# A change to a kernel

A Trainium2 kernel in raw Bass. Each change is traced through the code before it is run; then its result is given, and at the end why.

## The inputs

From the reference program:

~~~python
D_MODEL = 1024
BATCH = 1
SEQ = 256
DEPTH = 1
MEM_LEN = 256
W_A = D_MODEL
A_CONV = 3
W_B = D_MODEL
B_CONV = 31
X_HEADS = 4
X_HEAD_DIM = D_MODEL // X_HEADS
W_X = X_HEADS * X_HEAD_DIM
N_BRANCH = 3
N_IN = 3 * W_A + 2 * W_B + W_X + N_BRANCH * D_MODEL
SPLITS = [W_A, 2 * W_A, 3 * W_A, 3 * W_A + 2 * W_B, 3 * W_A + 2 * W_B + W_X]
N_GROUPS = 4
EXPERTS_PER_GROUP = 8
N_EXPERTS = N_GROUPS * EXPERTS_PER_GROUP
TOP_K_IN_GROUP = 2
D_FF_EXPERT = D_MODEL // 2
EPS = 1e-6
kernel_name = "hybrid_gated_conv_xattn_hmoe"
_drawn_inputs = setup_inputs
def setup_inputs(seed: int = 0) -> dict:
    key = jax.random.key(seed)
    ks = jax.random.split(key, 26)
    f32 = jnp.float32
    nrm = lambda k, shape, scale: jax.random.normal(k, shape, f32) * scale
    L, D = DEPTH, D_MODEL
    return {
        "x": nrm(ks[0], (BATCH, SEQ, D), 1.0),
        "mem": nrm(ks[1], (BATCH, MEM_LEN, D), 1.0),
        "mix_norm_g": 1.0 + nrm(ks[2], (L, D), 0.02),
        "mem_norm_g": 1.0 + nrm(ks[3], (L, D), 0.02),
        "w_in": nrm(ks[4], (L, D, N_IN), D ** -0.5),
        "b_gate": nrm(ks[5], (L, N_BRANCH * D), 0.02),
        "conv_a_w": nrm(ks[6], (L, A_CONV, W_A), A_CONV ** -0.5),
        "w_out_a": nrm(ks[7], (L, W_A, D), W_A ** -0.5),
        "b_glu": nrm(ks[8], (L, 2 * W_B), 0.02),
        "conv_b_w": nrm(ks[9], (L, B_CONV, W_B), B_CONV ** -0.5),
        "conv_b_b": nrm(ks[10], (L, W_B), 0.02),
        "ln_b_g": 1.0 + nrm(ks[11], (L, W_B), 0.02),
        "ln_b_b": nrm(ks[12], (L, W_B), 0.02),
        "w_out_b": nrm(ks[13], (L, W_B, D), W_B ** -0.5),
        "b_out_b": nrm(ks[14], (L, D), 0.02),
        "w_kv": nrm(ks[15], (L, D, 2 * W_X), D ** -0.5),
        "w_out_x": nrm(ks[16], (L, W_X, D), W_X ** -0.5),
        "w_o": nrm(ks[17], (L, D, D), D ** -0.5),
        "ffn_norm_g": 1.0 + nrm(ks[18], (L, D), 0.02),
        "w_group": nrm(ks[19], (L, D, N_GROUPS), D ** -0.5),
        "b_group": nrm(ks[20], (L, N_GROUPS), 0.01),
        "w_router": nrm(ks[21], (L, D, N_EXPERTS), D ** -0.5),
        "b_router": nrm(ks[22], (L, N_EXPERTS), 0.01),
        "w_gate_up": nrm(ks[23], (L, N_EXPERTS, D, 2 * D_FF_EXPERT), D ** -0.5),
        "w_down": nrm(ks[24], (L, N_EXPERTS, D_FF_EXPERT, D), D_FF_EXPERT ** -0.5),
        "final_norm_g": 1.0 + nrm(ks[25], (D,), 0.02),
    }
def setup_inputs(seed=0):
    import zlib
    import numpy as np
    out = dict(_drawn_inputs(seed))
    spreads = {}
    factors = {'mem_norm_g': 8.0,
     'b_gate': 5.542,
     'b_glu': 2.888,
     'conv_b_b': 2.955,
     'ln_b_g': 28.153,
     'ln_b_b': 24.594,
     'b_out_b': 19.254,
     'b_group': 50.04,
     'b_router': 36.1,
     'final_norm_g': 7.851,
     'ffn_norm_g': 6.869}
    for name, (base, spread) in spreads.items():
        noise = np.random.default_rng([zlib.crc32(name.encode()), seed]).standard_normal(out[name].shape)
        drawn = base * np.exp(spread * noise) if base else spread * noise
        out[name] = jnp.asarray(drawn.astype(out[name].dtype))
    for name, factor in factors.items():
        out[name] = (out[name] * factor).astype(out[name].dtype)
    return out
~~~

## The kernel

This version passes the check below. Parts that the changes do not touch are left out, as marked.

~~~python
import concourse.bass as bass
from concourse import mybir
from contextlib import ExitStack
D = 1024
T = 256
P = 128
KT = D // P
TT = T // P
HEADS = 4
HEAD_DIM = D // HEADS
TAPS_A = 3
TAPS_B = 31
GROUPS = 4
EPG = 8
E = GROUPS * EPG
FF = 512
EPS = 1e-6
SLOTS = 64
MAX_ROUNDS = T // SLOTS
PAIRS = E // 2
TURNS = PAIRS // 2
# ... lines 22 to 31 left out
PAD_E = 6
# ... lines 33 to 45 left out
for _name, _n in (("ident", P), ("ones", P), ("before", P), ("fold", SLOTS), ("slot_row", P)):
# ... lines 47 to 70 left out
i32 = mybir.dt.int32
# ... lines 72 to 74 left out
def hybrid_moe_kernel(nc, x, mem, w_dense, w_experts, w_route, cols, rows, consts, out):
    ctx = ExitStack()
    with ctx:
        base = (nc.sbuf_base + 63) // 64 * 64
        def at(name, offset, shape, dt=f32):
            return nc.alloc_sbuf_tensor_at(name, [P] + shape, dt, offset=base + offset)
# ... lines 81 to 95 left out
        xeT = at("xeT", A0, [2, KT, 2, 2 * SLOTS], r32)
# ... lines 97 to 99 left out
        x2 = at("x2", B0, [TT, D])
        gate = at("gate", B0 + 8 * KB, [KT, T])
        zT = at("zT", B0 + 8 * KB, [KT, T])
        conv = at("conv", B0 + 16 * KB, [KT, T])
        x_again = at("x_again", B0 + 16 * KB, [TT, D])
        lo_last = at("lo_last", B0 + 8 * KB, [HALF], r32)
        hi_last = at("hi_last", B0 + 16 * KB, [HALF], r32)
        u_sb = at("u_sb", B0 + 24 * KB, [KT, T])
        x_sb = at("x_sb", B0 + 24 * KB, [TT, D])
        z_sb = at("z_sb", B0 + 24 * KB, [TT, D])
        hT = at("hT", B0, [4, 2, 2 * SLOTS], r32)
        y_hi = at("y_hi", B0 + 4 * KB, [D], r32)
        y_lo = [at("y_lo0", A0 + 28 * KB, [FF], r32), at("y_lo1", B0 + 30 * KB, [FF], r32)]
        last_hT = at("last_hT", A0, [4, 2, 2 * SLOTS], r32)
        last_y = at("last_y", A0 + 8 * KB, [2, D], r32)
        gu_sb = at("gu_sb", B0 + 24 * KB, [2 * FF])
        silu_sb = at("silu_sb", B0 + 28 * KB, [4, 2, SLOTS])
        h_sb = silu_sb
        x3 = at("x3", B0 + 24 * KB, [TT, D])
        S0 = B0 + 32 * KB
        pick2 = at("pick2", S0, [2, TT, 3 * SLOTS], bf16)
        ident_bf = at("ident_bf", S0 + 2 * KB, [P], bf16)
        fold2 = at("fold2", S0 + 2 * KB + 256, [2, SLOTS])
        put_parts = at("put_parts", S0 + 2 * KB + 768, [2, PUT_AT + T], r32)
        put = put_parts[:, :, PUT_AT:PUT_AT + T]
        route = at("route", S0 + 2 * KB + 256, [704])
        minus_ident = at("minus_ident", S0 + KB + 512, [P], r32)
        part = at("part", S0, [2, T])
        fill_bf = at("fill_bf", S0, [512], bf16)
        square_out = at("square_out", S0, [512])
        ln_mean = at("ln_mean", S0 + 2 * KB, [T])
        ln_rstd = at("ln_rstd", S0 + 3 * KB, [T])
        S1 = S0 + 5 * KB
        cst = at("cst", S1, [N_CST])
        S2 = S1 + (4 * N_CST + 63) // 64 * 64
        col = at("col", S2, [N_COLS])
        S3 = S2 + (4 * N_COLS + 63) // 64 * 64
        route_w = at("route_w", S3, [(KT + 1) * (GROUPS + E)])
# ... lines 138 to 150 stand in the diff
        ps = ctx.enter_context(nc.psum_tensor("ps", [P, 8, 512], f32))
        def c_(name):
            return cst[:, CST[name][0]:CST[name][1]]
        ident, ones, before, fold = c_("ident"), c_("ones"), c_("before"), c_("fold")
        def vec(name, c, k=0):
            a = COL[name] + k * KT + c
            return col[:, a:a + 1]
        def sem(name):
            return ctx.enter_context(nc.semaphore(name))
        first_quarter_loaded, second_quarter_loaded, third_half_loaded = map(
            sem, ("first_quarter_loaded", "second_quarter_loaded", "third_half_loaded"))
        first_quarter_lo = sem("first_quarter_lo")
        raw_loaded = [sem(f"raw_loaded{s}") for s in range(RAW)]
        hi_made, lo_made, half_used = sem("hi_made"), sem("lo_made"), sem("half_used")
        bank_free = [sem(f"bank_free{b}") for b in range(RING)]
        mem_loaded, cst_loaded, col_loaded = map(sem, ("mem_loaded", "cst_loaded", "col_loaded"))
        wr_loaded, ffn_loaded, final_loaded, xagain_loaded = map(sem, ("wr_loaded", "ffn_loaded", "final_loaded", "xagain_loaded"))
        fill_ready = sem("fill_ready")
        x_tile_loaded = [sem("x_tile0_loaded"), sem("x_tile1_loaded")]
        sumsq, meansq, root, scaled, xT_turned, x_hi, x_lo = map(sem, ("sumsq", "meansq", "root", "scaled", "xT_turned", "x_hi", "x_lo"))
        memT_turned, mem_hi, mem_lo = map(sem, ("memT_turned", "mem_hi", "mem_lo"))
        glu_value, glu_gate, u_ready = map(sem, ("glu_value", "glu_gate", "u_ready"))
        a_value, a_cv, a_prod, a_hi, a_lo = map(sem, ("a_value", "a_cv", "a_prod", "a_hi", "a_lo"))
        gate_made, merged_a, merged_x, merged_all, merged_hi, merged_lo = map(
            sem, ("gate_made", "merged_a", "merged_x", "merged_all", "merged_hi", "merged_lo"))
        q_made, k_made, v_made = map(sem, ("q_made", "k_made", "v_made"))
        scored, score_max, exps, prob_made, probs_turned, probsT_made, attended, att_hi, att_lo = map(
            sem, ("scored", "score_max", "exps", "prob_made", "probs_turned", "probsT_made", "attended", "att_hi", "att_lo"))
        conv_step, ln_sum, ln_centred, ln_square, ln_sumsq, ln_var, ln_root, ln_scaled, b_silu, b_hi, b_lo = map(
            sem, ("conv_step", "ln_sum", "ln_centred", "ln_square", "ln_sumsq", "ln_var", "ln_root", "ln_scaled", "b_silu", "b_hi", "b_lo"))
        x2_made, z_made, z_part0, z_rest, z_part1, z_part2, zT_turned, zT_made, logits_done = map(
            sem, ("x2_made", "z_made", "z_part0", "z_rest", "z_part1", "z_part2", "zT_turned", "zT_made", "logits_done"))
        route_for_exp, route_exp, member_made, ranked, rank_made = map(
            sem, ("route_for_exp", "route_exp", "member_made", "ranked", "rank_made"))
        pads_set = sem("pads_set")
        loops_made, comb_made = sem("loops_made"), sem("comb_made")
        most_counted = sem("most_counted")
        first_again = sem("first_again")
        pick_made, put_made, gathered, xeT_hi, xeT_made = map(sem, ("pick_made", "put_made", "gathered", "xeT_hi", "xeT_made"))
        gate_out, up_out, slotted, slot_sums_made = map(sem, ("gate_out", "up_out", "slotted", "slot_sums_made"))
# ... lines 191 to 198 stand in the diff
        last_hi, last_lo, last_down, weighed, last_rstd, out1_made = map(
            sem, ("last_hi", "last_lo", "last_down", "weighed", "last_rstd", "out1_made"))
        ident_made, w_o_done, inverses, pool_chain = map(sem, ("ident_made", "w_o_done", "inverses", "pool_chain"))
        dve_chain, warm_ready, warm_used = map(sem, ("dve_chain", "warm_ready", "warm_used"))
        ln_mean_made, ln_rstd_made, conv_summed, squares_summed = map(
            sem, ("ln_mean_made", "ln_rstd_made", "conv_summed", "squares_summed"))
        X2_BANK = (6, 0, 1, 0)
        LOGIT_BANK = (7, 6)
        Y = [ps[:, b, :] for b in range(4)]
        G0, G1 = ps[:, 4, :], ps[:, 5, :]
        DN = [ps[:, 6, :], ps[:, 7, :]]
        def sums(t):
            return ps[:, 2 * t:2 * t + 2, :].rearrange("p a b -> p (a b)")
        def raw_slot(u):
            return (u + 2) % RAW_DENSE, u // RAW_DENSE
        RAW_BASE = [0] * RAW
        for u in range(N_UNITS):
            RAW_BASE[raw_slot(u)[0]] += 1
        def expert_slot(m):
            return (m + 4) % RAW
        def raw_flat(slot, h):
            return raw[:, slot, h * HALF:(h + 1) * HALF]
        def raw_half(slot, h):
            return raw_flat(slot, h).rearrange("p (a b) -> p a b", b=T)
        def conv_half(buf, N):
            return buf[:, N % CONV, :].rearrange("p (a b) -> p a b", b=T)
        def expert_half(buf, N):
            fourth = hi_last if buf is hi else lo_last
            return fourth[:, :] if N % (CONV + 1) == CONV else buf[:, N % (CONV + 1), :]
        NL = GROUPS + E
        R, route_at = {}, 0
        for name, n in (("logit", ROUTE_COLS), ("g_top", TOP), ("e_top", TOP), ("g_left", GROUPS + PAD_G),
                        ("e_left", PAD_E + E), ("g_off", GROUPS), ("p_g", 0), ("w1", 0),
                        ("g_exp", GROUPS), ("below", E), ("diff", 0), ("member", E), ("weights", E),
                        ("columns", 3 * PAIRS)):
            size = TT * max(n, 1)
            if name == "below":
                to_exp = route[:, route_at:route_at + TT * (E + 1)]
# ... lines 237 to 242 left out
        def gathered_view():
            return ps[:, 6:8, :].rearrange("p a (c x s) -> p (a c) x s", x=2, s=SLOTS)
        FIRST_GATHER = ((0, 2, 4), (2, 4, 6), (4, 8, 7))
        def first_gathered_view(piece):
            c0, c1, bank = FIRST_GATHER[piece]
            return ps[:, bank, 0:(c1 - c0) * 2 * SLOTS].rearrange("p (c x s) -> p c x s", x=2, s=SLOTS)
        block = ctx.enter_context(nc.Block())
        @block.sync
        def _(sp):
# ... lines 252 to 273 left out
            def load(slot, parity, j, q):
                sp.dma_start(raw[:, slot, :].rearrange("p (a n) -> p a n", a=1), experts[parity, q, :, bass.ds(j, 1), :])\
# ... lines 276 to 293 left out
            with sp.Fori(1, TURNS) as j:
                turn_loads(j, j, j - 1)
            sp.wait_ge(loops_made, 1)
            last_turn = nc.sync.value_load(loops[0:1, 0:1], min_val=TURNS - 1, max_val=MAX_ROUNDS * TURNS - 1)
            with sp.If(last_turn > TURNS - 1):
                with sp.Fori(TURNS, last_turn + 1) as j:
                    turn_loads(j, j % TURNS, (j + (TURNS - 1)) % TURNS)
            for q in (4, 5):
                sp.wait_ge(lo_made, 2 * STEP * last_turn + lo_of(q + 6))
                load(expert_slot(q + 6), 1, TURNS - 1, q)
# ... lines 304 to 310 left out
        @block.gpsimd
        def _(pool):
            for i in range(4):
                pool.wait_ge(glu_value, i + 1)
                pool.wait_ge(glu_gate, i + 1)
                nc.gpsimd.tensor_tensor(u_sb[:, 2 * i:2 * i + 2, :], u_sb[:, 2 * i:2 * i + 2, :],
                                        gate[:, 2 * i:2 * i + 2, :], ALU.mult).then_inc(u_ready, 1)
            pool_steps = [0]
            def pool_link(ins):
                pool_steps[0] += 1
                ins.then_inc(pool_chain, 1)
                pool.wait_ge(pool_chain, pool_steps[0])
            pool.wait_ge(ln_scaled, 2)
            nc.gpsimd.memset(R["logit"], ABOVE).then_inc(pads_set, 1)
            w1, p_g, member, weights, columns = R["w1"], R["p_g"], R["member"], R["weights"], R["columns"]
            rstd_t = stat[:, 20:22]
            pool.wait_ge(member_made, 1)
            scales = columns[:, :, PAIRS:3 * PAIRS]
            nc.gpsimd.tensor_tensor(scales, member, wide(rstd_t, E), ALU.mult)
            pool.wait_ge(inverses, 1)
            pool_link(nc.gpsimd.tensor_tensor(p_g, p_g, rstd_t, ALU.mult))
            pool.wait_ge(route_exp, 2)
            pool_link(nc.gpsimd.tensor_tensor(weights, R["below"], member, ALU.mult))
            total = columns[:, :, 0:PAIRS]
            pool_link(nc.gpsimd.tensor_tensor(total, weights[:, :, 0:PAIRS], weights[:, :, PAIRS:E], ALU.add))
            pool.wait_ge(inverses, 2)
            pool_link(nc.gpsimd.tensor_tensor(w1, w1, p_g, ALU.mult))
            pool_link(nc.gpsimd.tensor_tensor(total, total, wide(w1, PAIRS), ALU.mult))
            values = columns.rearrange("p t (v q) -> p t v q", v=3)
            parts = comb[:, :, :, :].rearrange("p t q (v k) -> p t v q k", v=3)
            for k in range(2):
                pool_link(nc.gpsimd.tensor_copy(parts[:, :, :, :, k], values))
                pool_link(nc.gpsimd.tensor_tensor(values, values, parts[:, :, :, :, k], ALU.subtract))
            nc.gpsimd.tensor_copy(parts[:, :, :, :, 2], values).then_inc(comb_made, 1)
            most, more_turns, further = stat[:, 12:13], stat[:, 13:14], stat[:, 14:15]
            pool.wait_ge(most_counted, 1)
            pool_link(nc.gpsimd.tensor_scalar(more_turns, most, float(SLOTS), float(TURNS), ALU.is_gt, ALU.mult))
# ... lines 348 to 359 stand in the diff
            return name, 2 * g + n % 2
        @block.scalar
        def _(act):
            def make_hi(N, slot, loaded, h):
                if N == 2:
                    act.wait_ge(third_half_loaded, 16)
                else:
                    act.wait_ge(raw_loaded[slot], loaded)
                if N >= CONV:
                    act.wait_ge(half_used, N - (CONV - 1))
                return nc.scalar.activation(conv_half(hi, N), raw_half(slot, h), ACT.Copy)
            def dense_hi(N):
                if N < DENSE:
                    slot, before_ = raw_slot(N // 2)
                    make_hi(N, slot, 16 * (before_ + 1), N % 2).then_inc(hi_made, 1)
                else:
                    m = (N - DENSE) // 2
                    slot = expert_slot(m)
                    make_hi(N, slot, 16 * (RAW_BASE[slot] + 1 + m // RAW), N % 2).then_inc(hi_made, 1)
            act.wait_ge(warm_ready, 1)
            nc.scalar.activation(stat[:, 23:24], stat[:, 23:24], ACT.Sqrt).then_inc(warm_used, 1)
            for t in range(TT):
                act.wait_ge(x_tile_loaded[t], 16)
                nc.scalar.activation(conv[:, 4 * t:4 * t + 4, :].rearrange("p a b -> p (a b)"), x_sb[:, t, :],
                                     ACT.Square, accum_out=stat[:, t:t + 1]).then_inc(sumsq, 1)
                act.wait_ge(meansq, t + 1)
                nc.scalar.activation(stat[:, 6 + t:7 + t], stat[:, 4 + t:5 + t], ACT.Sqrt).then_inc(root, 1)
            act.wait_ge(col_loaded, 16)
            for c in range(KT):
                act.wait_ge(xT_turned, c // 2 + 1)
                nc.scalar.activation(inA[:, 0, c, :], ps[:, 4 + c // 2, (c % 2) * T:(c % 2 + 1) * T], ACT.Copy,
                                     scale=vec("mix_g", c)).then_inc(x_hi, 1)
            act.wait_ge(hi_made, 2)
            dense_hi(1)
            dense_hi(2)
            def mem_squares():
                act.wait_ge(mem_loaded, 16)
# ... lines 397 to 441 left out
            def expert_xeT(i, par):
                act.wait_ge(gathered, i)
                nc.scalar.activation(xeT[:, par, :, :, 0:SLOTS], gathered_view(), ACT.Copy).then_inc(xeT_hi, 1)
# ... lines 445 to 465 left out
            def rank_constants():
                nc.scalar.activation(before_bf[:, :], before, ACT.Copy)
                nc.scalar.activation(ones_bf[:, :], ones, ACT.Copy).then_inc(rank_consts, 1)
# ... lines 469 to 485 left out
            for n in range(DENSE):
                name, q4 = stage_of(n)
                bank, b = ps[:, n % RING, :], n % RING
                two = slice(2 * q4, 2 * q4 + 2)
# ... lines 490 to 493 left out
                if name in ("glu_value", "glu_gate"):
# ... lines 495 to 501 left out
                    act.sem_inc(glu_value if name == "glu_value" else glu_gate, 1)
                elif name in ("gate0", "gate1", "gate2"):
# ... lines 504 to 514 left out
                    act.sem_inc(gate_made, 1)
                elif name in ("a_value", "q", "k"):
# ... lines 517 to 519 left out
                    act.sem_inc(bank_free[b], 1)
# ... lines 521 to 523 left out
                elif name == "v" and n % 2 == 1:
# ... lines 525 to 531 left out
                    act.sem_inc(v_made, 1)
# ... lines 533 to 566 left out
            for piece, (c0, c1, _) in enumerate(FIRST_GATHER):
                act.wait_ge(first_gathered, piece + 1)
                nc.scalar.activation(xeT[:, 0, c0:c1, :, 0:SLOTS], first_gathered_view(piece), ACT.Copy).then_inc(first_xeT_hi, 1)
            act.wait_ge(x2_made, 4)
            expert_hi(0, 0, 3)
            def first_slots_again(i, par):
                act.wait_ge(pick_made, i + 1)
                nc.scalar.activation(pick2[:, par, :, 2 * SLOTS:3 * SLOTS], pick2[:, par, :, 0:SLOTS],
# ... lines 575 to 582 left out
            def hT_hi(count, hT=hT):
                act.wait_ge(h_made, count)
                nc.scalar.activation(hT[:, :, :, 0:SLOTS], h_sb[:, :, :, :], ACT.Copy).then_inc(h_hi, 1)
# ... lines 586 to 590 left out
            def step(j, r, turn_before=None):
# ... lines 592 to 626 left out
                act.wait_ge(slotted, i + 1)
# ... lines 628 to 654 left out
            act.wait_ge(loops_made, 1)
            last_turn = nc.scalar.value_load(loops[0:1, 0:1], min_val=TURNS - 1, max_val=MAX_ROUNDS * TURNS - 1)
            turn_before = nc.scalar.value_load(loops[0:1, 1:2], min_val=TURNS - 2, max_val=MAX_ROUNDS * TURNS - 2)
            with act.Fori(1, last_turn) as j:
# ... lines 659 to 696 left out
        def _(dve):
            chain = [0]
            def link(ins):
                chain[0] += 1
                ins.then_inc(dve_chain, 1)
# ... lines 702 to 712 left out
            def rstd(sums, mean, rooted, r):
                roots[0] += 1
                nc.vector.tensor_scalar(stat[:, mean:mean + 2], stat[:, sums:sums + 2], 1.0 / D, EPS,
                                        ALU.mult, ALU.add).then_inc(meansq, 1)
# ... lines 717 to 720 left out
            for t in range(TT):
                dve.wait_ge(sumsq, t + 1)
                roots[0] += 1
                nc.vector.tensor_scalar(stat[:, 4 + t:5 + t], stat[:, t:t + 1], 1.0 / D, EPS,
                                        ALU.mult, ALU.add).then_inc(meansq, 1)
                dve.wait_ge(root, roots[0])
                link(nc.vector.reciprocal(stat[:, 20 + t:21 + t], stat[:, 6 + t:7 + t]))
                nc.vector.tensor_scalar(x_sb[:, t, :], x_sb[:, t, :], stat[:, 20 + t:21 + t], None,
                                        ALU.mult).then_inc(scaled, 1)
            first_raw = raw_half(raw_slot(0)[0], 0)
            for quarter, ks in enumerate((slice(0, KT // 2), slice(KT // 2, KT))):
# ... lines 732 to 738 left out
            for c in range(KT):
                dve.wait_ge(x_hi, c // 2 * 2 + 2)
                nc.vector.scalar_tensor_tensor(inA[:, 1, c, :], ps[:, 4 + c // 2, (c % 2) * T:(c % 2 + 1) * T],
                                               vec("mix_g", c), inA[:, 0, c, :].bitcast(f32), ALU.mult,
                                               ALU.subtract).then_inc(x_lo, 1)
            dense_lo(1)
            def mem_scale():
# ... lines 746 to 748 left out
                for t in range(TT):
                    nc.vector.tensor_scalar(mem_sb[:, t, :], mem_sb[:, t, :], stat[:, 22 + t:23 + t], None,
                                            ALU.mult).then_inc(scaled, 1)
            def mem_parts(pair_):
                for c in (2 * pair_, 2 * pair_ + 1):
                    dve.wait_ge(mem_hi, 2 * pair_ + 2)
                    nc.vector.scalar_tensor_tensor(inB[:, 1, c, :], ps[:, 6 + pair_ % 2, (c % 2) * T:(c % 2 + 1) * T],
                                                   vec("mem_g", c), inB[:, 0, c, :].bitcast(f32), ALU.mult,
                                                   ALU.subtract).then_inc(mem_lo, 1)
            def softmax_max(h):
# ... lines 759 to 764 left out
                nc.vector.tensor_scalar(m, m, HEAD_DIM ** -0.5, None, ALU.mult).then_inc(score_max, 1)
            def softmax_norm(h):
# ... lines 767 to 769 left out
                for t in range(TT):
                    nc.vector.tensor_scalar(probs[:, h, t, :], probs[:, h, t, :], stat[:, s + t:s + t + 1], None,
                                            ALU.mult).then_inc(prob_made, 1)
# ... lines 773 to 779 left out
            def conv_taps(count):
                for s in range(conv_done[0], min(conv_done[0] + count, TAPS_B * KT)):
                    shift, c = s // KT, s % KT
                    w = vec("conv_b", c, TAPS_B - 1 - shift)
                    if shift == 0:
                        dve.wait_ge(u_ready, c // 2 + 1)
                        nc.vector.tensor_scalar(conv[:, c, :], u_sb[:, c, :], w, vec("conv_b_b", c), ALU.mult,
                                                ALU.add).then_inc(conv_step, 1)
                    else:
                        dve.wait_ge(conv_step, s - KT + 1)
                        nc.vector.scalar_tensor_tensor(conv[:, c, shift:T], u_sb[:, c, 0:T - shift], w,
                                                       conv[:, c, shift:T], ALU.mult, ALU.add).then_inc(conv_step, 1)
# ... lines 792 to 796 left out
            def conv_sum():
                dve.wait_ge(conv_step, TAPS_B * KT)
                nc.vector.tensor_reduce(ln_rstd[:, :], over_tiles(conv[:, :, :]), AX.X, ALU.add).then_inc(conv_summed, 1)
            def square_sum():
                dve.wait_ge(ln_square, 2)
                dve.wait_ge(ln_centred, 2)
                nc.vector.tensor_reduce(ln_mean[:, :], over_tiles(u_sb[:, :, :]), AX.X, ALU.add).then_inc(squares_summed, 1)
            def ln_centre():
                dve.wait_ge(ln_sum, 1)
                nc.vector.tensor_scalar(ln_mean[:, :], ps[:, 6, 0:T], 1.0 / D, None, ALU.mult).then_inc(ln_mean_made, 1)
# ... lines 807 to 810 left out
            def ln_variance():
                dve.wait_ge(ln_sumsq, 1)
                nc.vector.tensor_scalar(ln_rstd[:, :], ps[:, 7, 0:T], 1.0 / D, EPS, ALU.mult, ALU.add).then_inc(ln_var, 1)
            def ln_scale():
# ... lines 815 to 818 left out
                for h in range(2):
                    nc.vector.tensor_tensor(conv[:, 4 * h:4 * h + 4, :], conv[:, 4 * h:4 * h + 4, :],
                                            all_channels(ln_mean[:, :]), ALU.mult).then_inc(ln_scaled, 1)
# ... lines 822 to 825 left out
            def z_scaled(g, t):
                dve.wait_ge(ffn_loaded, 16)
                dve.wait_ge(x2_made, 2 * g + t + 1)
                half_row = slice(g * 512, (g + 1) * 512)
                nc.vector.tensor_tensor(z_sb[:, t, half_row], x2[:, t, half_row], ffn_row[:, half_row], ALU.mult).then_inc(z_made, 1)
            def z_remainder(g, t):
                dve.wait_ge(z_made, 2 * g + t + 1)
                dve.wait_ge(z_part0, 2 * g + t + 1)
                half_row = slice(g * 512, (g + 1) * 512)
                nc.vector.tensor_tensor(z_sb[:, t, half_row], z_sb[:, t, half_row], z_parts[:, 0, t, half_row],
                                        ALU.subtract).then_inc(z_rest, 1)
            def z_third(g, t):
                dve.wait_ge(z_rest, 2 * g + t + 1)
                dve.wait_ge(z_part1, 2 * g + t + 1)
                half_row = slice(g * 512, (g + 1) * 512)
# ... lines 841 to 857 left out
            for n in range(DENSE):
# ... lines 859 to 862 left out
                two = slice(2 * q4, 2 * q4 + 2)
                if name in ("a_c", "a_b", "out_a", "out_x", "out_b"):
                    dve.wait_ge(half_used, n + 1)
                if name == "a_c":
                    dve.wait_ge(a_value, q4 + 1)
                    nc.vector.tensor_tensor(a_mid[:, two, :], bank2, a_mid[:, two, :], ALU.mult).then_inc(bank_free[b], 1)
                    dve.wait_ge(bank_free[b], n // RING + 1)
                    dve.wait_ge(u_ready, 4)
                    for c in (2 * q4, 2 * q4 + 1):
                        nc.vector.tensor_scalar(gate[:, c, :], a_mid[:, c, :], vec("conv_a", c, TAPS_A - 1), None,
                                                ALU.mult).then_inc(a_cv, 1)
                    for shift in range(1, TAPS_A):
                        for c in (2 * q4, 2 * q4 + 1):
                            dve.wait_ge(a_cv, 2 * TAPS_A * q4 + 2 * (shift - 1) + c % 2 + 1)
                            nc.vector.scalar_tensor_tensor(gate[:, c, shift:T], a_mid[:, c, 0:T - shift],
                                                           vec("conv_a", c, TAPS_A - 1 - shift),
                                                           gate[:, c, shift:T], ALU.mult, ALU.add).then_inc(a_cv, 1)
                elif name == "a_b":
                    dve.wait_ge(a_cv, 2 * TAPS_A * (q4 + 1))
                    nc.vector.tensor_tensor(gate[:, two, :], bank2, gate[:, two, :], ALU.mult).then_inc(a_prod, 1)
                    dve.wait_ge(a_prod, q4 + 1)
                    dve.sem_inc(bank_free[b], 1)
                elif name == "out_a":
                    dve.wait_ge(gate_made, q4 + 1)
                    nc.vector.tensor_tensor(merged[:, two, :], bank2, gate[:, two, :], ALU.mult).then_inc(merged_a, 1)
                    dve.wait_ge(merged_a, q4 + 1)
                    dve.sem_inc(bank_free[b], 1)
                elif name == "out_x":
                    dve.wait_ge(gate_made, 4 + q4 + 1)
                    link(nc.vector.tensor_tensor(part[:, :, :], bank2, gate[:, two, :], ALU.mult))
                    dve.sem_inc(bank_free[b], 1)
                    nc.vector.tensor_tensor(merged[:, two, :], merged[:, two, :], part[:, :, :], ALU.add).then_inc(merged_x, 1)
                    dve.wait_ge(merged_x, q4 + 1)
                elif name == "out_b":
                    dve.wait_ge(gate_made, 8 + q4 + 1)
                    for k in range(2):
                        c = 2 * q4 + k
                        link(nc.vector.scalar_tensor_tensor(part[:, k, :], bank2[:, k, :], vec("b_out", c),
                                                            gate[:, c, :], ALU.add, ALU.mult))
                    dve.sem_inc(bank_free[b], 1)
                    nc.vector.tensor_tensor(merged[:, two, :], merged[:, two, :], part[:, :, :], ALU.add).then_inc(merged_all, 1)
                elif name == "w_o" and n % 2 == 1:
# ... lines 905 to 907 left out
                    for t in range(TT):
# ... lines 909 to 919 left out
                        nc.vector.tensor_tensor(x2[:, t, 512 * g:512 * g + 512], ps[:, (n - 1 + t) % RING, :],
                                                x_again[:, t, 512 * g:512 * g + 512], ALU.add).then_inc(x2_made, 1)
# ... lines 922 to 951 left out
            link(nc.vector.tensor_reduce(stat[:, 8:10], stat[:, 0:4].rearrange("p (t g) -> p t g", g=2), AX.X, ALU.add))
            roots[0] += 1
            nc.vector.tensor_scalar(stat[:, 4:6], stat[:, 8:10], 1.0 / D, EPS, ALU.mult, ALU.add).then_inc(meansq, 1)
# ... lines 955 to 960 left out
            e_cols, g_cols = slice(PAD_E, PAD_E + E), slice(PAD_E + E, PAD_E + E + GROUPS)
# ... lines 962 to 970 left out
            for t in range(TT):
                ins = nc.vector.scalar_tensor_tensor(logit[:, t, PAD_E:PAD_E + NL], ps[:, LOGIT_BANK[t], 0:NL],
                                                     stat[:, 20 + t:21 + t], br, ALU.mult, ALU.add)
            link(ins)
            largest(g_top, slice(PAD_E + E, ROUTE_COLS))
            link(take_out(g_left, g_top, slice(PAD_E + E, ROUTE_COLS)))
            nc.vector.tensor_tensor(g_exp, logit[:, :, g_cols], g_top[:, :, PAD_G:TOP].to_broadcast([P, TT, GROUPS]),
                                    ALU.subtract).then_inc(route_for_exp, 1)
            link(nc.vector.tensor_scalar(g_off, g_left[:, :, 0:GROUPS], TAKEN, -BIG, ALU.not_equal, ALU.mult))
            for t in range(TT):
                by_group = logit[:, t, e_cols].rearrange("p (g e) -> p g e", e=EPG)
                ins = nc.vector.tensor_tensor(by_group, by_group,
                                              g_off[:, t, :].rearrange("p (g o) -> p g o", o=1).to_broadcast([P, GROUPS, EPG]),
                                              ALU.add)
            link(ins)
            largest(e_top, slice(0, PAD_E + E))
            link(take_out(e_left, e_top, slice(0, PAD_E + E)))
            link(nc.vector.tensor_scalar(member, e_left[:, :, e_cols], TAKEN, None, ALU.is_equal))
            nc.vector.tensor_tensor(either_bf[:, :, :], member[:, :, 0:PAIRS], member[:, :, PAIRS:E], ALU.add).then_inc(member_made, 1)
# ... lines 990 to 993 left out
            def xeT_lo(i, par):
                dve.wait_ge(xeT_hi, i)
                nc.vector.tensor_tensor(xeT[:, par, :, :, SLOTS:2 * SLOTS], gathered_view(),
                                        xeT[:, par, :, :, 0:SLOTS].bitcast(f32), ALU.subtract).then_inc(xeT_made, 1)
            def make_pick(par, q):
                slots = c_("slot_row")[:, 0:SLOTS].rearrange("p (t x s) -> p t x s", t=1, x=1).to_broadcast([P, TT, 2, SLOTS])
                of_slot = rank_tab[:, :, q, :].rearrange("p t o (x c) -> p t (o x) c", c=1).to_broadcast([P, TT, 2, SLOTS])
                both = pick2[:, par, :, 0:2 * SLOTS].rearrange("p t (x s) -> p t x s", s=SLOTS)
                nc.vector.tensor_tensor(both, slots, of_slot, ALU.is_equal).then_inc(pick_made, 1)
            dve.wait_ge(route_exp, 1)
            link(nc.vector.tensor_reduce(p_g, g_exp, AX.X, ALU.add))
            nc.vector.reciprocal(p_g, p_g).then_inc(inverses, 1)
            dve.wait_ge(ranked, 1)
            rk = ps[:, 5, 0:2 * PAIRS].rearrange("p (t e) -> p t e", e=PAIRS)
            for x, of in enumerate((member[:, :, 0:PAIRS], member[:, :, PAIRS:E])):
                ins = nc.vector.scalar_tensor_tensor(rank_tab[:, :, 0:PAIRS, x], rk, 1.0, of, ALU.add, ALU.mult)
            ins.then_inc(rank_made, 1)
            dve.wait_ge(rank_made, 1)
            make_pick(0, slice(0, 1))
            dve.wait_ge(route_exp, 2)
            link(nc.vector.tensor_scalar(w1, diff, 1.0, None, ALU.add))
# ... lines 1015 to 1017 left out
            def first_xeT_lo(piece):
                c0, c1, _ = FIRST_GATHER[piece]
                dve.wait_ge(first_xeT_hi, piece + 1)
                nc.vector.tensor_tensor(xeT[:, 0, c0:c1, :, SLOTS:2 * SLOTS], first_gathered_view(piece),
                                        xeT[:, 0, c0:c1, :, 0:SLOTS].bitcast(f32), ALU.subtract).then_inc(first_xeT_made, 1)
            first_xeT_lo(0)
            first_xeT_lo(1)
            make_pick(1, slice(1, 2))
            nc.vector.tensor_reduce(stat[:, 12:13], ps[:, 5, 2 * PAIRS:3 * PAIRS], AX.X, ALU.max).then_inc(most_counted, 1)
# ... lines 1027 to 1029 left out
            def last_expert_lo(k):
                m, N0 = (2 * STEP - 4 + k) // 2, DENSE + 2 * STEP - 4 + k
                dve.wait_ge(hi_made, 2 * STEP * last_turn + (N0 + 2))
                for kt, made in enumerate((last_lo_top, lo_made)):
                    rows_ = slice(kt * D, (kt + 1) * D)
                    nc.vector.tensor_tensor(expert_half(lo, N0)[:, rows_], raw_flat(expert_slot(m), k % 2)[:, rows_],
                                            expert_half(hi, N0)[:, rows_].bitcast(f32), ALU.subtract).then_inc(made, 1)
            def slot_weights(i, par):
                dve.wait_ge(put_made, i + 1)
                nc.vector.tensor_reduce(slot_sums[:, par, :],
                                        put_parts[:, par, 0:WEIGHT_COLS].bitcast(f32).rearrange("p (v k) -> p v k", k=3),
                                        AX.X, ALU.add).then_inc(slot_sums_made, 1)
            def hT_lo(count, hT=hT):
                dve.wait_ge(h_made, count)
                dve.wait_ge(h_hi, count)
                nc.vector.tensor_tensor(hT[:, :, :, SLOTS:2 * SLOTS], h_sb[:, :, :, :], hT[:, :, :, 0:SLOTS].bitcast(f32),
                                        ALU.subtract).then_inc(h_lo, 1)
            def y_out_lo(g, bank, done):
                nc.vector.tensor_tensor(y_lo[g][:, :], bank, y_hi[:, g * 512:(g + 1) * 512].bitcast(f32),
                                        ALU.subtract).then_inc(done, 1)
            def step(j, r, last_turn_=False):
                first = isinstance(j, int)
                last_pair = last_turn_ and r == 1
                i = 2 * j + r
                start = first and i == 0
                at_half = 0 if start else STEP * r - 4
                def more(*halves):
                    for k in halves:
                        expert_lo(j, at_half, k)
                if start:
                    more(4, 5, 6, 7)
                else:
                    more(2, 3)
                    more(4, 5, 6, 7, 8)
                if not last_pair:
                    xeT_lo(i + 1, (r + 1) % 2)
                slot_weights(i, r)
                if start:
                    more(8)
                else:
                    hT_lo(i)
                more(9)
                if last_pair:
# ... lines 1073 to 1081 stand in the diff
                dve.wait_ge(up_folded, i + 1)
                if not start:
                    dve.wait_ge(h_lo, i)
                up = G1[:, 0:4 * SLOTS].rearrange("p (f o s) -> p f o s", o=1, s=SLOTS).to_broadcast([P, 4, 2, SLOTS])
                nc.vector.tensor_tensor(h_sb[:, :, :, :], silu_sb[:, :, :, :], up, ALU.mult).then_inc(h_made, 1)
                if last_pair:
                    more(11)
# ... lines 1089 to 1095 stand in the diff
                step(j, 0)
                step(j, 1)
            step(last_turn, 0, True)
            step(last_turn, 1, True)
            for k in range(4):
                last_expert_lo(k)
            for g in range(2):
                dve.wait_ge(last_hi, g + 1)
                half_row = slice(g * 512, (g + 1) * 512)
                nc.vector.tensor_tensor(last_y[:, 1, half_row], (G0, G1)[g], last_y[:, 0, half_row].bitcast(f32),
                                        ALU.subtract).then_inc(last_lo, 1)
            dve.wait_ge(final_loaded, 16)
            def weigh(t, g):
                half_row = slice(g * 512, (g + 1) * 512)
                dve.wait_ge(sumsq3, 2 * t + g + 1)
                nc.vector.tensor_tensor(x3[:, t, half_row], Y[2 * t + g], raw[:, 0, half_row], ALU.mult).then_inc(weighed, 1)
            def mean_square(t):
                dve.wait_ge(sumsq3, 2 * t + 2)
                link(nc.vector.tensor_reduce(stat[:, 8 + t:9 + t], stat[:, 2 * t:2 * t + 2], AX.X, ALU.add))
                nc.vector.tensor_scalar(stat[:, 4 + t:5 + t], stat[:, 8 + t:9 + t], 1.0 / D, EPS, ALU.mult, ALU.add).then_inc(meansq, 1)
            def last_inverse(t):
                dve.wait_ge(root, 5 + t)
                nc.vector.reciprocal(stat[:, 20 + t:21 + t], stat[:, 6 + t:7 + t]).then_inc(last_rstd, 1)
                dve.wait_ge(last_rstd, t + 1)
            weigh(0, 0)
            mean_square(0)
            weigh(0, 1)
            last_inverse(0)
            weigh(1, 0)
            mean_square(1)
            dve.wait_ge(weighed, 2)
            nc.vector.tensor_scalar(x3[:, 0, 512:D], x3[:, 0, 512:D], stat[:, 20:21], None, ALU.mult).then_inc(out_made, 1)
            last_inverse(1)
            nc.vector.scalar_tensor_tensor(x3[:, 1, 512:D], Y[3], stat[:, 21:22], raw[:, 0, 512:D], ALU.mult,
                                           ALU.mult).then_inc(out_made, 1)
        @block.tensor
        def _(pe):
            mm = nc.tensor.matmul
# ... lines 1134 to 1195 left out
            def contraction(N, acts, tile_done=None):
# ... lines 1197 to 1199 left out
                for t in range(TT):
                    dst = ps[:, (N - h + t) % RING, :]
                    for k in range(4):
                        tok = slice(t * P, (t + 1) * P)
                        first, end = h == 0 and k == 0, h == 1 and k == 3
                        mm(dst, acts[:, 0, 4 * h + k, tok], w_hi[:, k, :], start=first, stop=False, skip_group_check=True)
# ... lines 1206 to 1215 left out
            with pe.Fori(1, 2 * LOOPED // RING) as it:
# ... lines 1217 to 1316 left out
            pe.wait_ge(rank_consts, 1)
            pe.wait_ge(member_made, 1)
            mm(ps[:, 5, 0:PAIRS], before_bf[:, :], either_bf[:, 0, :], start=True, stop=True)
            mm(ps[:, 5, PAIRS:2 * PAIRS], ones_bf[:, :], either_bf[:, 0, :], start=True, stop=False)
            mm(ps[:, 5, PAIRS:2 * PAIRS], before_bf[:, :], either_bf[:, 1, :], start=False, stop=True)
            mm(ps[:, 5, 2 * PAIRS:3 * PAIRS], ones_bf[:, :], either_bf[:, 0, :], start=True, stop=False)
            mm(ps[:, 5, 2 * PAIRS:3 * PAIRS], ones_bf[:, :], either_bf[:, 1, :], start=False, stop=True).then_inc(ranked, 1)
            def first_gather(piece):
                c0, c1, bank = FIRST_GATHER[piece]
                for part_ in range(3):
                    pe.wait_ge((z_part0, z_part1, z_part2)[part_], TT if c1 <= 4 else 2 * TT)
                    for t in range(TT):
                        for c in range(c0, c1):
                            last = mm(ps[:, bank, (c - c0) * 2 * SLOTS:(c - c0 + 1) * 2 * SLOTS],
                                      z_parts[:, part_, t, c * P:(c + 1) * P], pick2[:, 0, t, 0:2 * SLOTS],
                                      start=(part_ == 0 and t == 0 and c == c0), stop=(part_ == 2 and t == TT - 1),
                                      skip_group_check=True)
                last.then_inc(first_gathered, 1)
            def gather(i, par, tiles=range(KT)):
                pe.wait_ge(pick_made, i + 1)
                for c in tiles:
                    dst = ps[:, 6 + c // 4, c % 4 * 2 * SLOTS:(c % 4 + 1) * 2 * SLOTS]
                    for k in range(3 * TT):
                        part_, t = k // TT, k % TT
                        last = mm(dst, z_parts[:, part_, t, c * P:(c + 1) * P],
                                  pick2[:, par, t, 0:2 * SLOTS],
# ... lines 1343 to 1345 left out
            def gate_or_up(j, at_half, k, par, pieces=()):
# ... lines 1347 to 1349 left out
                for kt in range(4):
                    if pieces:
                        pe.wait_ge(first_xeT_made, pieces[kt])
# ... lines 1353 to 1382 left out
            pe.wait_ge(pick_made, 1)
            for piece in range(3):
                first_gather(piece)
            def step(j, r, q, turn_before=None):
                first = isinstance(j, int)
# ... lines 1388 to 1390 left out
                start = first and i == 0
# ... lines 1392 to 1396 left out
                if start:
                    pe.wait_ge(first_xeT_made, 3)
                if not first:
                    y_remainder(pair_before)
                gate_or_up(j, at_half, 1, r)
                if not first:
# ... lines 1403 to 1406 left out
                if not first:
# ... lines 1408 to 1420 left out
                def picked(t, x):
                    return pick2[:, r, t, x * SLOTS:(x + 2) * SLOTS]
# ... lines 1423 to 1433 left out
                last.then_inc(slotted, 1)
# ... lines 1435 to 1439 left out
                for f in range(FF // P):
                    last = mm(G0[:, f * 2 * SLOTS:(f + 1) * 2 * SLOTS], gu_sb[:, f * P:(f + 1) * P],
                              fold2[:, :, :].rearrange("p x s -> p (x s)"), start=True, stop=True, skip_group_check=True)
                last.then_inc(gate_folded, 1)
                def fold_up():
                    pe.wait_ge(up_out, i + 1)
                    for f in range(FF // P):
                        last = mm(G1[:, f * SLOTS:(f + 1) * SLOTS], gu_sb[:, FF + f * P:FF + (f + 1) * P], fold,
# ... lines 1448 to 1461 left out
            step(0, 0, slice(0, 1))
            step(0, 1, slice(1, 2))
            pe.wait_ge(loops_made, 1)
            last_turn = nc.tensor.value_load(loops[0:1, 0:1], min_val=TURNS - 1, max_val=MAX_ROUNDS * TURNS - 1)
            turn_before = nc.tensor.value_load(loops[0:1, 1:2], min_val=TURNS - 2, max_val=MAX_ROUNDS * TURNS - 2)
            with pe.Fori(1, last_turn) as j:
                step(j, 0, bass.ds(j % TURNS * 2, 1))
                step(j, 1, bass.ds(j % TURNS * 2 + 1, 1))
            step(last_turn, 0, slice(PAIRS - 2, PAIRS - 1), turn_before)
            step(last_turn, 1, slice(PAIRS - 1, PAIRS), turn_before)
# ... lines 1472 to 1508 left out
def kernel(x, mem, mix_norm_g, mem_norm_g, w_in, b_gate, conv_a_w, w_out_a, b_glu,
# ... lines 1510 to 1522 left out
    put_const("fold", np.concatenate([np.eye(SLOTS), np.eye(SLOTS)]))
    put_const("slot_row", np.arange(P) % SLOTS + 1)
# ... lines 1525 to 1531 left out
    gate_up = np.asarray(w_gate_up[0]).reshape(2, PAIRS, KT, P, 2, FF).transpose(1, 4, 0, 3, 2, 5).reshape(PAIRS, 4, P, UNIT)
    down = np.asarray(w_down[0]).reshape(2, PAIRS, FF // P, P, D).transpose(1, 0, 3, 2, 4).reshape(PAIRS, 2, P, UNIT)
# ... lines 1534 to 1552 left out
~~~

## The check

Each version is built for the chip and then run in the instruction-level simulator with its race detector on. The run must end, and the outputs must be finite and agree with the reference within bounds. A version can fail by a data race, a semaphore race, a deadlock, NaN or inf, wrong values, a read of memory that it has not written, or a refusal by the build. The simulator fills memory that was never written with NaN and refuses most reads of bytes that still belong to an earlier tile.

## Change 1, to the kernel above

~~~diff
--- before.py
+++ after.py
@@ -138,13 +138,13 @@
         wr = route_w[:, 0:KT * (GROUPS + E)].rearrange("p (k n) -> p k n", n=GROUPS + E)
         br = route_w[:, KT * (GROUPS + E):(KT + 1) * (GROUPS + E)]
         S4 = S3 + (4 * (KT + 1) * (GROUPS + E) + 63) // 64 * 64
-        rank_tab = at("rank_tab", S4, [TT, (MAX_ROUNDS + 1) * PAIRS, 2])
-        S5 = S4 + 4 * TT * (MAX_ROUNDS + 1) * PAIRS * 2
+        rank_tab = at("rank_tab", S4, [TT, PAIRS, 2])
+        S5 = S4 + 4 * TT * PAIRS * 2
         comb = at("comb", S5, [TT, PAIRS, WEIGHT_COLS], bf16)
         S6 = S5 + (2 * TT * PAIRS * WEIGHT_COLS + 63) // 64 * 64
         stat = at("stat", S6, [24])
         slot_sums = at("slot_sums", S6 + 96, [2, 3])
-        loops = at("loops", S6 + 128, [2], i32)
+        loops = at("loops", S6 + 128, [3], i32)
         either_bf = at("either_bf", S6 + 192, [TT, PAIRS], bf16)
         before_bf = at("before_bf", S6 + 256, [P], bf16)
         ones_bf = at("ones_bf", S6 + 512, [P], bf16)
@@ -191,8 +191,9 @@
         fold2_made, gate_folded, up_folded = map(sem, ("fold2_made", "gate_folded", "up_folded"))
         silu_made, h_made, h_hi, h_lo = map(sem, ("silu_made", "h_made", "h_hi", "h_lo"))
         y_rest = sem("y_rest")
-        rank_consts, rounds_made, first_gathered, first_xeT_hi, first_xeT_made = map(
-            sem, ("rank_consts", "rounds_made", "first_gathered", "first_xeT_hi", "first_xeT_made"))
+        pick_free, picks_read = sem("pick_free"), sem("picks_read")
+        rank_consts, rank_lowered, first_gathered, first_xeT_hi, first_xeT_made = map(
+            sem, ("rank_consts", "rank_lowered", "first_gathered", "first_xeT_hi", "first_xeT_made"))
         y_hi_made, y_lo_made, combined = map(sem, ("y_hi_made", "y_lo_made", "combined"))
         sumsq3, out_made, stored = map(sem, ("sumsq3", "out_made", "stored"))
         last_lo_top = sem("last_lo_top")
@@ -348,12 +349,32 @@
             for r in range(2, MAX_ROUNDS):
                 pool_link(nc.gpsimd.tensor_scalar(further, most, float(SLOTS * r), float(TURNS), ALU.is_gt, ALU.mult))
                 pool_link(nc.gpsimd.tensor_tensor(more_turns, more_turns, further, ALU.add))
+            nc.gpsimd.tensor_scalar(loops[:, 2:3], more_turns, 1.0 / TURNS, 1.0, ALU.mult, ALU.add)
             nc.gpsimd.tensor_scalar(loops[:, 1:2], more_turns, float(TURNS - 2), None, ALU.add)
             nc.gpsimd.tensor_scalar(loops[:, 0:1], more_turns, float(TURNS - 1), None, ALU.add).then_inc(loops_made, 1)
-            for r in range(1, MAX_ROUNDS + 1):
-                ins = nc.gpsimd.tensor_scalar(rank_tab[:, :, r * PAIRS:(r + 1) * PAIRS, :], rank_tab[:, :, 0:PAIRS, :],
-                                              -float(SLOTS * r), None, ALU.add)
-            ins.then_inc(rounds_made, 1)
+            pool.wait_ge(loops_made, 1)
+            rounds = nc.gpsimd.value_load(loops[0:1, 2:3], min_val=1, max_val=MAX_ROUNDS)
+            def make_pick(q):
+                for t in range(TT):
+                    for x in range(2):
+                        last = nc.gpsimd.tensor_scalar(pick2[:, q % 2, t, x * SLOTS:(x + 1) * SLOTS], c_("slot_row")[:, 0:SLOTS],
+                                                       rank_tab[:, t, q, x:x + 1], None, ALU.is_equal)
+                last.then_inc(pick_made, 1)
+            with pool.Fori(0, rounds) as r:
+                for q in range(2, PAIRS):
+                    pool.wait_ge(slotted, PAIRS * r + (q - 1))
+                    pool.sem_inc(pick_free, 1)
+                    make_pick(q)
+                pool.wait_ge(pick_made, PAIRS * r + PAIRS)
+                pool.sem_inc(picks_read, 1)
+                nc.gpsimd.tensor_scalar(rank_tab[:, :, :, :], rank_tab[:, :, :, :], -float(SLOTS), None, ALU.add).then_inc(rank_lowered, 1)
+                for q in range(2):
+                    pool.wait_ge(slotted, PAIRS * r + (PAIRS + q - 1))
+                    pool.sem_inc(pick_free, 1)
+                    if q == 0:
+                        pool.wait_ge(rank_lowered, r + 1)
+                        pool.sem_inc(picks_read, 1)
+                    make_pick(q)
         def stage_of(n):
             name = UNITS[n // 2][0]
             g = UNITS[n // 2][2] % D // 512
@@ -1073,9 +1094,6 @@
                     more(10)
                 elif not start:
                     more(10, 11)
-                if not last_turn_:
-                    dve.wait_ge(slotted, i + 1)
-                    make_pick(r, slice(r + 2, r + 3) if first else bass.ds(2 * j + (r + 2), 1))
                 if not start and not last_pair:
                     more(12, 13)
                 dve.wait_ge(silu_made, i + 1)
@@ -1089,7 +1107,6 @@
                     hT_lo(i + 1, last_hT)
             step(0, 0)
             step(0, 1)
-            dve.wait_ge(rounds_made, 1)
             dve.wait_ge(loops_made, 1)
             last_turn = nc.vector.value_load(loops[0:1, 0:1], min_val=TURNS - 1, max_val=MAX_ROUNDS * TURNS - 1)
             with dve.Fori(1, last_turn) as j:
~~~

### Trace

1. The diff, hunk by hunk.
 - Layout: `rank_tab` shrinks from [TT, 5*16, 2] to [TT, 16, 2], `S5` follows it, and `loops` grows to three int32.
 - Semaphores: `pick_free`, `picks_read` and `rank_lowered` are new; `rounds_made` goes.
 - Pool: it writes `loops[:, 2:3]`, loads it as `rounds`, then loops over rounds making picks into `pick2`, raising `pick_made`, and lowering `rank_tab` by 64 per round.
 - Vector `step`: the `slotted` wait and `make_pick` are removed.
 - Vector, before its loop: the `rounds_made` wait is removed.

2. Layout. `rank_tab` takes 2*16*2*4 = 256 bytes, so `S5 = S4 + 256` stays 64-aligned. `loops` occupies S6+128 to S6+140, and `either_bf` starts at S6+192. Total space shrinks. The vector engine's remaining `make_pick` calls use q = 0 and q = 1, inside 16. The pool uses q = 0 to 15. No index leaves the table.

3. Round count. `more_turns` is 8 times the number of extra rounds, built through `pool_link`. The new value is `more_turns / 8 + 1`, which is exact: 0 gives 1 and 24 gives 4, inside the declared bounds. `loops[:, 2:3]` is written before the instruction that raises `loops_made`, and `pool.wait_ge(loops_made, 1)` stands before the load. The Trainium skill's GPSIMD page says that an instruction completes only when all eight cores are done and that each core goes on to the next instruction after its own share. The third completion therefore covers core 0's earlier write to partition 0.

4. Operand legality. The pick is a `tensor_scalar` with an SBUF fp32 input, a [P, 1] fp32 SBUF scalar and a bf16 SBUF output. No PSUM is involved. `is_gt` and bf16 outputs already occur on this engine. Reading `rank_tab[:, t, q, x:x+1]` follows the DVE writes through `most_counted`, which the vector engine raises after `rank_made`. `slot_row` was already read by the vector engine's first picks, upstream of the same semaphore.

5. Can a `pick_made` count be met by the wrong increment? The vector engine gives counts 1 and 2. Its `most_counted` instruction follows `make_pick(1, ...)` on a FIFO engine, and the pool waits for `most_counted` before its first pick. Pool counts start at 3 for q = 2. After q = 15 the count is 16, and after the next q = 0 and q = 1 it is 18. Two engines increment, but in one fixed order.

6. First trips at r = 0. For q = 2 the pool waits `slotted >= 1`, so pair 0 has been read from `pick2` parity 0. PE reads that parity in `first_gather` and in `picked`, both before `last.then_inc(slotted, 1)`. The activation engine's copy into the third slot range comes before PE's use of it, though the wait joining those two is left out. For q = 3 the pool waits `slotted >= 2`, so parity 1 is free. In the middle, q = 9 waits `slotted >= 8`, which covers pair 7 of the same parity.

7. Does a cycle arise? `gather(i + 1)` in step i needs `pick_made >= i + 2`. The pick for pair i + 1 needs `slotted >= i`, raised in step i - 1. With i = 1, `gather(2)` needs count 3, which needs `slotted >= 1` from step 0. `loops_made` depends only on routing work done before the steps. The chain always points to an earlier step.

8. Lowering. The pool waits `pick_made >= 16r + 16`, so all sixteen picks of the round, including the vector engine's reads of q = 0 and q = 1, have finished. It then subtracts 64. The next q = 0 waits `slotted >= 16r + 15` and `rank_lowered >= r + 1`. At r = 1 the count before lowering is 18 + 14 = 32, which equals 16 + 16. Nonmembers hold 0, then -64, so they never equal a slot of 1 to 64. A rank of 65 becomes 1 in round 1. This reproduces the old table of shifted copies.

9. Last trip. With `rounds = R`, the steps number 2 * 8R = 16R, so `slotted` ends at 16R. The trailing q = 0 and q = 1 wait for 16R - 1 and 16R; both are reached. They write two picks that no step reads. Their counts, 16R + 1 and 16R + 2, are waited for by no printed line.

10. Do those two spare writes meet anything else? `pick2` covers S0 to S0 + 1536 bytes: 2 * 2 * 192 * 2. PE's reads of pair 16R - 2 and pair 16R - 1 precede the respective `slotted`. `minus_ident` begins exactly at S0 + 1536. `part` and `fill_bf` belong to earlier work. `square_out` also starts at S0, spanning 2048 bytes. If the closing squares that raise `sumsq3` were written there, nothing printed would order them after the spare picks. The activation lines that raise `sumsq3` are left out, so their destination is unknown. This stays an open risk, not a shown race.

11. Waits lost with the removed vector block. Each step had `wait_ge(slotted, i + 1)` before `more(12, 13)`. The step still waits `up_folded >= i + 1`, which PE raises after `slotted`, before it reads G1 and writes `h_sb`. So only `more(12, 13)` runs without the old wait. It writes expert halves; the body of `expert_lo` is left out, but the last turn already ran without that `slotted` wait. The vector engine no longer reads the shifted table, so dropping `rounds_made` removes no needed order.

12. `pick_free` and `picks_read` are raised and never waited on in print. The sequencer handles each preceding wait in order, so the picks behind it are still held back. No wait depends on their values.

13. Weighing. Counts, parities, lowering and termination all agree. The riskiest new access is the pool's pick into `pick2`, ordered against its readers by `pool.wait_ge(slotted, PAIRS * r + (q - 1))`. The main residual risk is a data race between the spare final picks and a scratch buffer sharing S0. With no printed line establishing that access, the forecast is a pass.

Verdict before the run: it passes the check (chance of passing: 62 in 100).

### Result

The version passed the check. It also gave the right result on a Trainium2 chip.

## Why change 1 passed

A near version failed with a data race:

~~~text
RaceCondition: Single-core race (core 0)
WRITE(rank_tab_98) without proper synchronization with prior op READ(rank_tab_98) which is Pool instruction #82, but this WRITE is only synchronized with Pool instructions through #81.
Prior Instruction I-617 :  PL TensorScalarPtr wait:S[slotted]>=R[Pool_tmp_614] out=[dt.bfloat16@pick2_84_set+384:[[768, 128], [1, 64]]] in=[dt.float32@cst_95_set+448:[[576, 128], [1, 64]], dt.float32@rank_tab_98_set+30:[[64, 128], [1, 1]]] op0=AluOpType.is_equal reverse0=False op1=AluOpType.bypass reverse1=False apply_transpose=False is_tensor_scalar_addr=False is_scalar_tensor_tensor=False is_tensor_tensor_scan=False negate_second_output=False 
[cut]
~~~

From that version to this one:

~~~diff
--- before.py
+++ after.py
@@ -192,4 +192,5 @@
         silu_made, h_made, h_hi, h_lo = map(sem, ("silu_made", "h_made", "h_hi", "h_lo"))
         y_rest = sem("y_rest")
+        pick_free, picks_read = sem("pick_free"), sem("picks_read")
         rank_consts, rank_lowered, first_gathered, first_xeT_hi, first_xeT_made = map(
             sem, ("rank_consts", "rank_lowered", "first_gathered", "first_xeT_hi", "first_xeT_made"))
@@ -363,9 +364,15 @@
                 for q in range(2, PAIRS):
                     pool.wait_ge(slotted, PAIRS * r + (q - 1))
+                    pool.sem_inc(pick_free, 1)
                     make_pick(q)
+                pool.wait_ge(pick_made, PAIRS * r + PAIRS)
+                pool.sem_inc(picks_read, 1)
                 nc.gpsimd.tensor_scalar(rank_tab[:, :, :, :], rank_tab[:, :, :, :], -float(SLOTS), None, ALU.add).then_inc(rank_lowered, 1)
-                pool.wait_ge(rank_lowered, r + 1)
                 for q in range(2):
                     pool.wait_ge(slotted, PAIRS * r + (PAIRS + q - 1))
+                    pool.sem_inc(pick_free, 1)
+                    if q == 0:
+                        pool.wait_ge(rank_lowered, r + 1)
+                        pool.sem_inc(picks_read, 1)
                     make_pick(q)
         def stage_of(n):
~~~

`rank_tab` now holds one copy, and the Pool engine lowers it in place once per round. The weak spot is therefore the write by `tensor_scalar(rank_tab[:, :, :, :], ...)` directly behind the picks that read the same bytes.

In this version `pool.wait_ge(pick_made, PAIRS * r + PAIRS)` stands between them. For r = 0 it needs 16: two vector picks and fourteen Pool picks. For r = 1 it needs 32.

The near version lacked that wait. Its message names a read of `rank_tab_98_set+30`. Element 30 is t = 0, q = 15, x = 0, a pick of the round's last pair. It is Pool #82, and the write is ordered only through #81. The cut message does not print the write, but the lowering is the only printed write of `rank_tab` that comes after a Pool pick.

The rule comes from the message: issue order on Pool does not order a write behind an earlier read of the same bytes, so a wait or an explicit drain must. The other side is closed by `pool.wait_ge(rank_lowered, r + 1)` before the next q = 0 pick.

The near version also lacked `pick_free` and `picks_read`. No printed line waits on them, and in its message the `slotted` wait rides on the pick itself. They likely keep waits as separate instructions. No run isolates them.

The trace in hindsight. The forecast was right. Step 8 decided it: it names the `pick_made` wait and counts it correctly, though step 13 calls the pick into `pick2` the riskiest access, where the near version broke on `rank_tab`.

Step 11 is false in "Each step had `wait_ge(slotted, i + 1)`": the removed block stood under `if not last_turn_`, so the two last-turn steps had none. Its conclusion survives.

Steps 6, 7, 10 and 11 rest partly on left-out lines: the activation copy's joining wait, the `gather` calls, the writer behind `sumsq3`, and `expert_lo`. The pass shows that the checker found no race from the spare final picks in its run. It does not show where the closing squares go. Step 12 sees that no printed wait uses `pick_free` or `picks_read`, but gives no purpose for them.

To carry over. When a table of precomputed copies becomes one table updated in place, check for a semaphore wait or an explicit drain between the last reads and the update, and between the update and the next reads, even when all are on the Pool queue.
